# A change to a kernel

A Trainium2 kernel in raw Bass. Each change is traced through the code before it is run; then its result is given, and at the end why.

## The inputs

From the reference program:

~~~python
D_MODEL = 1024
BATCH = 1
SEQ = 512
DEPTH = 2
DEC_BATCH = 1
DEC_SEQ = 256
PAST_LEN = 128
N_META = 16
BLOCK = 128
WINDOW = 128
N_HEADS = 8
N_KV_HEADS = 2
GQA_GROUP = N_HEADS // N_KV_HEADS
HEAD_DIM = 64
Q_DIM = N_HEADS * HEAD_DIM
KV_DIM = N_KV_HEADS * HEAD_DIM
POOL_DIM = D_MODEL // 2
POOL_WINDOWS = (2, 4, 8, 16)
N_POOL_GROUPS = len(POOL_WINDOWS)
POOL_GROUP = POOL_DIM // N_POOL_GROUPS
IN_DIM = Q_DIM + 2 * KV_DIM + POOL_DIM
MIX_DIM = Q_DIM + POOL_DIM
N_FOURIER_GROUPS = 4
FOURIER_GROUP = D_MODEL // N_FOURIER_GROUPS
D_FF = 2816
N_EVEN = (DEPTH + 1) // 2
N_ODD = DEPTH // 2
EPS = 1e-6
NEG_INF = -1e30
kernel_name = "hybrid_bidir_swa_pool_fnet_encoder"
_drawn_inputs = setup_inputs
def setup_inputs(seed: int = 0) -> dict:
    key = jax.random.key(seed)
    ks = jax.random.split(key, 20)
    f32 = jnp.float32
    def nrm(k, shape, scale):
        return jax.random.normal(k, shape, f32) * scale
    def gain(k, shape):
        return 1.0 + 0.02 * jax.random.normal(k, shape, f32)
    return {
        "x_prompt": nrm(ks[0], (BATCH, SEQ, D_MODEL), 1.0),
        "x_sample": nrm(ks[1], (DEC_BATCH, DEC_SEQ, D_MODEL), 1.0),
        "meta_tokens": nrm(ks[2], (N_META, D_MODEL), 1.0),
        "norm_ffn1": gain(ks[3], (DEPTH, D_MODEL)),
        "ffn1_w_gate": nrm(ks[4], (DEPTH, D_MODEL, D_FF), D_MODEL ** -0.5),
        "ffn1_w_up": nrm(ks[5], (DEPTH, D_MODEL, D_FF), D_MODEL ** -0.5),
        "ffn1_w_down": nrm(ks[6], (DEPTH, D_FF, D_MODEL), D_FF ** -0.5),
        "norm_mix": gain(ks[7], (DEPTH, D_MODEL)),
        "w_in_ap": nrm(ks[8], (N_EVEN, D_MODEL, IN_DIM), D_MODEL ** -0.5),
        "attn_sink": nrm(ks[9], (N_EVEN, N_HEADS), 0.5),
        "pool_w": nrm(ks[10], (N_EVEN, N_POOL_GROUPS, POOL_GROUP, POOL_GROUP), POOL_GROUP ** -0.5),
        "pool_scale": gain(ks[11], (N_EVEN, POOL_DIM)),
        "w_out_ap": nrm(ks[12], (N_EVEN, MIX_DIM, D_MODEL), MIX_DIM ** -0.5),
        "w_out_fourier": nrm(ks[13], (N_ODD, D_MODEL, D_MODEL), D_MODEL ** -0.5),
        "norm_ffn2": gain(ks[14], (DEPTH, D_MODEL)),
        "ffn2_w_gate": nrm(ks[15], (DEPTH, D_MODEL, D_FF), D_MODEL ** -0.5),
        "ffn2_w_up": nrm(ks[16], (DEPTH, D_MODEL, D_FF), D_MODEL ** -0.5),
        "ffn2_w_down": nrm(ks[17], (DEPTH, D_FF, D_MODEL), D_FF ** -0.5),
        "norm_final": gain(ks[18], (D_MODEL,)),
    }
def setup_inputs(seed=0):
    import zlib
    import numpy as np
    out = dict(_drawn_inputs(seed))
    spreads = {}
    factors = {'norm_ffn1': 5.222,
     'norm_mix': 3.657,
     'attn_sink': 60.352,
     'pool_scale': 5.024,
     'norm_ffn2': 6.078,
     'norm_final': 8.391}
    for name, (base, spread) in spreads.items():
        noise = np.random.default_rng([zlib.crc32(name.encode()), seed]).standard_normal(out[name].shape)
        drawn = base * np.exp(spread * noise) if base else spread * noise
        out[name] = __import__('jax').numpy.asarray(drawn.astype(out[name].dtype))
    for name, factor in factors.items():
        out[name] = (out[name] * factor).astype(out[name].dtype)
    return out
~~~

## The kernel

This version passes the check below. Parts that the changes do not touch are left out, as marked.

~~~python
from contextlib import ExitStack
from dataclasses import dataclass
import numpy as np
import concourse.bass as bass
from concourse import mybir
from concourse.alu_op_type import AluOpType as ALU
P = 128
D_MODEL, D_FF, N_META = 1024, 2816, 16
L_PROMPT, L_SAMPLE = 512 + N_META, 256 + N_META
SEQS = ((0, L_PROMPT), (L_PROMPT, L_SAMPLE))
T = L_PROMPT + L_SAMPLE
TH = T // 2
KD = D_MODEL // P
KP = KD // 2
FF_TILES = D_FF // P
EPS = 1e-6
N_HEADS, HEAD_DIM, WINDOW = 8, 64, 128
POOL_WINDOWS = (2, 4, 8, 16)
NEG_INF = -1e30
PAD = 8
POOL_AT = (PAD, PAD + L_PROMPT + 2 * PAD)
POOL_W = T + 4 * PAD
ATT_TILES = [(s0, L, t, min(P, L - t)) for s0, L in SEQS for t in range(0, L, P)]
SCORES = 16
HEAD_ORDER = (0, 4, 1, 5, 2, 6, 3, 7)
ATT_ORDER = [3, 6, 1, 2, 0, 5, 4, 7]
END_ROWS = ATT_TILES[ATT_ORDER[-1]][3]
# ... lines 28 to 36 left out
UNITS = []
# ... lines 38 to 46 left out
NU = len(UNITS)
NQ = NU // 4
KEYS = 3 * P
FT = [(106, [0, 106, 212, 318, L_PROMPT - 106]), (92, [0, 92, L_SAMPLE - 92])]
FT_TILES = [(SEQS[s][0] + t, FT[s][0], s) for s in range(2) for t in FT[s][1]]
FOLD = [L // 2 + 2 for _, L in SEQS]
# ... lines 53 to 56 left out
NORMS = ("ffn1_0", "mix_0", "ffn2_0", "ffn1_1", "mix_1", "ffn2_1", "final")
# ... lines 58 to 60 left out
FFN_TOKENS = (
# ... lines 62 to 68 left out
CHUNK_AT = (0, 4, 8, 12, 16)
PLAIN_CHUNK = len(CHUNKS) - 1
# ... lines 71 to 75 left out
FORM_AT = {"B11": 0, "B21": 1, "B22": 2, "T1": 3, "T2": 4, "T3": 5, "N4": 6, "B12": 6}
# ... lines 77 to 88 left out
QUARTER = KP * P
QUARTER_AT = {"A11": 0, "A21": QUARTER, "A12": 2 * QUARTER, "A22": 3 * QUARTER}
NS = 6
# ... lines 92 to 94 left out
N_IN = 10
# ... lines 96 to 112 left out
END_PARTS = ((0, 512, N_META), (512, 256, S0 + N_META))
END_TILES = [n // P for _, n, _ in END_PARTS]
W_UNITS = []
# ... lines 116 to 118 left out
GU = [[0] * FF_TILES for _ in range(N_FFN)]
# ... lines 120 to 122 left out
WIN, WOUT, WF = [], [], []
# ... lines 124 to 137 left out
def plan_raw(what, cols, kind="raw"):
    load = plan_load(what, cols)
    LAST_UNIT[load] = len(W_UNITS)
    W_UNITS.append(Unit(kind, {kind: load}, 0, cols))
    return len(W_UNITS) - 1
def plan_strassen(what):
    of = {name: plan_load((*what, name), QUARTER) for name in ("A21", "A11", "A22", "A12")}
    first = len(W_UNITS)
# ... lines 146 to 156 left out
def plan_ffn(f):
# ... lines 158 to 168 left out
    for m in range(KD):
        DN[f][m] = len(W_UNITS)
        for part, k in enumerate(parts_of(CMAX)):
            if f == ENDING[0]:
                KEPT[len(W_UNITS)] = CMAX * P * m + parts_of(CMAX)[0] * P * part
            plan_raw(("rest", f, 2 * m + part), k * P)
def plan_square(name, first_units, blocks):
    for r in range(blocks):
        first_units.append(len(W_UNITS))
        for half in range(2):
# ... lines 179 to 185 stand in the diff
for _m in range(KD):
    WF.append(len(W_UNITS))
    _n = plan_load(("w_fourier", _m), FK * P)
    for _kind, _at, _cols in (("even", 0, 4 * P), ("raw", 8 * P, P), ("odd", 0, 4 * P)):
        if _kind != "raw":
            FOLD_AT[len(W_UNITS)] = len(FOLD_AT) + 1
# ... lines 192 to 260 left out
def build(nc, x, gains, sinks, ident_in, alibi_in, alibi_end_in, sink_end_in, edges_in, pool_w_in,
# ... lines 262 to 268 left out
    def scope(tensors):
        own = ExitStack()
        out = [own.enter_context(nc.sbuf_tensor(name, shape, dt)) for name, shape, dt in tensors]
        own.close()
        return out
    def sem(name):
        return ctx.enter_context(nc.semaphore(name))
    def as32(ap):
        return ap.bitcast(f32)
# ... lines 278 to 280 left out
    gain = sb("gain", [P, len(NORMS) * KD + 4])
    sink = sb("sink", [P, N_HEADS])
    ident = sb("ident", [P, P])
    ones = sb("ones", [P, P])
    minus_half = sb("minus_half", [P, KD])
    rstd = sb("rstd", [P, T])
    var = sb("var", [P, KD])
    rstd_tok = sb("rstd_tok", [P, KD])
    WL, XF, AC = NS * QUARTER, 7 * KP * TH, 7 * 2 * TH
# ... lines 290 to 295 left out
    (w_sum, _, xf32, _, act32, square_g, sum_sq_g) = scope([
        ("w_sum", [P, NS, QUARTER], f32),
        ("xfh32", [P, 7, KP, TH], f32), ("xf32", [P, 7, KP, TH], f32),
        ("acth32", [P, 7, 2, TH], f32), ("act32", [P, 7, 2, TH], f32),
        ("square_g", [P, T], f32), ("sum_sq_g", [P, T], f32)])
    (_, plain_hi_act, _, plain_lo_act) = scope([
        ("before_ph", [P, WL + 2 * XF], f32), ("plain_hi_act", [P, CMAX, T], f32r),
        ("fill_ph", [P, AC - CMAX * T], f32), ("plain_lo_act", [P, CMAX, T], f32r)])
    (_, plain_act_h32, _, plain_act) = scope([
        ("before_p32", [P, WL + 2 * XF], f32), ("plain_act_h32", [P, CMAX, T], f32),
        ("fill_p32", [P, AC - CMAX * T], f32), ("plain_act", [P, CMAX, T], f32)])
    (_, square_x1, square_x2, _, sum_sq_x, square_x0) = scope([
        ("before_sq", [P, WL + 5 * KP * TH], f32), ("square_x1", [P, T], f32), ("square_x2", [P, T], f32),
        ("fill_sq", [P, XF - 2 * T], f32), ("sum_sq_x", [P, T], f32), ("square_x0", [P, T], f32)])
    squares_x = (square_x0, square_x1, square_x2)
    (_, kept_hi, _, kept_lo) = scope([
        ("w_lo_k", [P, WL], f32),
        ("kept_hi", [P, KD * CMAX * P], f32r), ("fill_k", [P, XF - KD * CMAX * P], f32),
        ("kept_lo", [P, KD * CMAX * P], f32r)])
# ... lines 315 to 317 left out
    rest = 2 * XF - 2 * KD * T - projected - len(ATT_TILES) * P - 2 * (4 + END_KEYS) - 8 - 8 * END_ROWS
    (_, xn_hi, xn_lo, q_sb, k_sb, v_sb, u_pad, v_tok, alibi_end, sink_end, q_end, _, mx_hi, mx_lo) = scope([
        ("w_lo_m", [P, WL], f32),
        ("xn_hi", [P, KD, T], f32r), ("xn_lo", [P, KD, T], f32r),
        ("q_sb", [P, 4, T], f32), ("k_sb", [P, T], f32), ("v_sb", [P, T], f32),
        ("u_pad", [P, 4, POOL_W], f32), ("v_tok", [P, len(ATT_TILES), P], f32),
# ... lines 324 to 334 stand in the diff
        ("fill_pool", [P, 3 * T - 2 * POOL_W], f32), ("pool_w", [P, 4, P], f32),
        ("fill_alibi", [P, 5 * T - 4 * P], f32), ("alibi", [P, N_HEADS, 1 + KEYS], f32),
        ("edges", [P, 4, 2, 2, PAD], f32)])
# ... lines 338 to 351 left out
    (_, pd3_hi, pd3_lo, _, dft_hi, dft_lo) = scope([
        ("before_pd3", [P, WL + XF + 3 * KP * TH], f32),
        ("pd3_hi", [P, 2, NF], f32r), ("pd3_lo", [P, 2, NF], f32r),
        ("fill_dft", [P, XF - 3 * KP * TH - 4 * NF + 2 * AC + 3 * T + TH - DFT], f32),
        ("dft_hi", [P, 2, DCOL], f32r), ("dft_lo", [P, 2, DCOL], f32r)])
    pd_hi_of, pd_lo_of = (pd0_hi, pd1_hi, pd2_hi, pd3_hi), (pd0_lo, pd1_lo, pd2_lo, pd3_lo)
    banks = ctx.enter_context(nc.psum_tensor("banks", [P, 8, 512], f32))
    AUX, STAT = 6, 6
    SUM53, OWN2 = 2, 3
    def slot(s, cols=TH):
        return banks[:, 2 * s:2 * s + 2, 0:cols]
    def two(ap):
        return ap.rearrange("p (b t) -> p b t", b=2)
# ... lines 365 to 367 left out
    mix_in = sem("mix_in")
# ... lines 369 to 377 left out
    unit_done = sem("unit_done")
# ... lines 379 to 393 left out
    in_evac = sem("in_evac")
    out_added = sem("out_added")
    four_added = sem("four_added")
    t1_gained = sem("t1_gained")
    form_added = sem("form_added")
# ... lines 399 to 423 left out
        if NORM_FFN.get(NORMS[i]) in EARLY:
# ... lines 425 to 442 left out
    def table(r, cols, rows=P):
# ... lines 444 to 453 left out
        for half, bank_runs in enumerate(FFN_TOKENS[f]):
# ... lines 455 to 471 left out
    def _(sp):
# ... lines 473 to 492 left out
        for dst, src in ((sink, sinks), (ident, ident_in)):
# ... lines 494 to 503 left out
        for part, (_, n, t) in enumerate(END_PARTS):
            for m in range(KD):
                sp.wait_ge(y_done, part * KD + m + 1)
                sp.dma_start(y[:, m * T + t:m * T + t + n], h[:, m, t:t + n]).then_inc(y_out, 16)
        sp.wait_ge(y_out, 2 * 16 * KD)
    pad_done = sem("pad_done")
    pooled_done = sem("pooled_done")
    pool_chain = sem("pool_chain")
    v_tok_ps = sem("v_tok_ps")
    q_end_done = sem("q_end_done")
    v_tok_done = sem("v_tok_done")
    score_ps = sem("score_ps")
    score_done = sem("score_done")
    sink_set = sem("sink_set")
    prob_done = sem("prob_done")
    prob_t_ps = sem("prob_t_ps")
    prob_t_done = sem("prob_t_done")
    rden_done = sem("rden_done")
    norm_done = sem("norm_done")
# ... lines 523 to 528 stand in the diff
    yx_zero = sem("yx_zero")
    cd_ps = sem("cd_ps")
    cd_hi = sem("cd_hi")
    cd_done = sem("cd_done")
    yx_done = sem("yx_done")
    pd_ps = sem("pd_ps")
    pd_hi = sem("pd_hi")
# ... lines 536 to 548 left out
    def prob_of(x, j):
        part = prob_t[:, x.at % 2, x.side, j]
        if x.full:
            return part[..., x.head, :]
# ... lines 553 to 559 stand in the diff
    @block.gpsimd
    def _(pool):
        nc.gpsimd.memset(ones[:, :], 1.0).then_inc(setup_done, 1)
        nc.gpsimd.memset(minus_half[:, :], -0.5).then_inc(setup_done, 1)
# ... lines 564 to 582 left out
        def network(f, name):
            first = GU[f][0] + 8
# ... lines 585 to 593 left out
        for g, w in enumerate(POOL_WINDOWS):
# ... lines 595 to 599 left out
            src, dst, size = pool_a, pool_b, 2
            while size < w:
# ... lines 602 to 605 left out
                src, dst = dst, src
            ends = (POOL_AT[0] + L_PROMPT - PAD, POOL_AT[1] + L_SAMPLE - PAD)
            for side, (a, b) in enumerate((POOL_AT, ends)):
                part = src[:, a:b + PAD].rearrange("p c -> p c")
                for s, at in enumerate((a, b)):
                    last = nc.gpsimd.tensor_tensor(src[:, at:at + PAD], src[:, at:at + PAD],
                                                   edges[:, g, s, side, :], ALU.mult)
                    if not (side and s):
                        last.then_inc(pool_chain, 1)
                        chain[0] += 1
            then(last)
            a, b = POOL_AT[0], POOL_AT[1] + L_SAMPLE
            then(nc.gpsimd.tensor_scalar(dst[:, a:b], src[:, a:b], 1.0 / w, None, ALU.mult))
            nc.gpsimd.tensor_tensor(u[:, a:b], dst[:, a:b], u[:, a:b], ALU.subtract)\
                .then_inc(pooled_done, 1)
            pool.wait_ge(pooled_done, g + 1)
        network(1, "ffn2_0")
        network(2, "ffn1_1")
        pool.wait_ge(unit_done, WF[0])
        nc.gpsimd.memset(as32(yx_hi[:, :, :]), 0.0).then_inc(yx_zero, 1)
        nc.gpsimd.memset(as32(yx_lo[:, :, :]), 0.0).then_inc(yx_zero, 1)
        power(norm_of("mix_1"))
        pool.wait_ge(yx_zero, 2)
        def fold(m):
            for n in (WF[m], WF[m] + 2):
                u = W_UNITS[n]
                loaded(pool, u.of[u.kind])
                pool.wait_ge(unit_done, n - NS + 1)
                at = LOADS[u.of[u.kind]].at
                a, b = raw[:, at:at + 4 * P], raw[:, at + 4 * P:at + 8 * P]
                if u.kind == "even":
                    nc.gpsimd.tensor_tensor(w_sum[:, n % NS, :], a, b, ALU.add).then_inc(fold_done, 1)
                else:
                    nc.gpsimd.tensor_tensor(w_sum[:, n % NS, :], b, a, ALU.subtract).then_inc(fold_done, 1)
        cd = 0
        for kind, g in CD_ORDER:
            if kind == "cd":
                cd += 1
                pool.wait_ge(cd_done, 8 * cd)
                for (dst, src) in ((yx_hi, y_hi), (yx_lo, y_lo)):
                    for s, (rows, _) in enumerate(FT):
                        c = slice(0, 5) if s == 0 else slice(5, 8)
                        last = nc.gpsimd.tensor_copy(dst[0:rows, c, g:g + 1],
# ... lines 649 to 661 left out
    def _(act):
        A = nc.scalar
# ... lines 664 to 680 left out
        def weights_to(k, limit=N_UNITS):
            while made[0] < N_UNITS and HI_ORDER[made[0]] < limit and due(HI_ORDER[made[0]]) <= k + HI_AHEAD:
                weight_hi(HI_ORDER[made[0]])
                made[0] += 1
# ... lines 685 to 828 left out
        def ffn(f, norm_after):
            C = FFN_COLS[f]
# ... lines 831 to 921 left out
        for n, m in enumerate(TILES[0]):
            act.wait_ge(h_in[m], 16)
            norm_tile(0, m)
# ... lines 925 to 938 stand in the diff
            for c in (first, first + 1):
                u = 4 * q + c
                act.wait_ge(score_done, u + 1)
                A.activation(score_of(u, 0, 1 + k1 - k0), score_of(u, 0, 1 + k1 - k0), ACT.Exp,
                             bias=row_min[0:rows, q % 2, c:c + 1], scale=-1.0,
                             accum_out=row_sum[0:rows, q % 2, c:c + 1]).then_inc(prob_done, 1)
        def pooled_out(g):
            act.wait_ge(pool_ps, g + 1)
            sc = gain[:, len(NORMS) * KD + g:len(NORMS) * KD + g + 1]
            A.activation(two(u_pad[:, g, 0:T]), slot(2 + g % 2), ACT.Copy, scale=sc).then_inc(pool_even, 1)
        def prob_copy(u):
            x = UNITS[u]
            k0, k1 = keys_of(x.tile)
            act.wait_ge(prob_t_ps, u + 1)
            if x.at >= 2 and UNITS[u - 1].at < x.at:
                act.wait_ge(tile_out, x.at - 1)
            n = -(-(k1 - k0) // P)
            A.activation(prob_of(x, slice(0, n)),
                         banks[:, 4 + u % 2, 0:n * P].rearrange("p (j r) -> p j r", r=P)[:, :, 0:x.rows],
                         ACT.Copy).then_inc(prob_t_done, 1)
        def out_hi(at):
            s0, L, t, rows = ATT_TILES[ATT_ORDER[at]]
            act.wait_ge(tile_out, at + 1)
# ... lines 962 to 988 stand in the diff
            if m < KD - 1:
                norm_tile(norm_of("ffn2_0"), m)
        ffn(1, norm_of("ffn1_1"))
# ... lines 992 to 994 left out
        for kind, g in CD_ORDER:
            if kind == "cd":
                for i, (t0, rows, s) in enumerate(FT_TILES):
# ... lines 998 to 1000 left out
                    A.activation(y_hi[0:rows, g % 2, i, :], banks[0:rows, cd_bank(cd), 0:DCOL], ACT.Copy,
                                 scale=rstd_tok[0:rows, i:i + 1]).then_inc(cd_hi, 1)
# ... lines 1003 to 1023 left out
    def _(dve):
        V = nc.vector
# ... lines 1026 to 1048 left out
        def weights_to(k, limit=N_UNITS):
            while made[0] <= min(k + LO_AHEAD, limit - 1):
                while summed[0] <= min(made[0] - LO_AHEAD + SUM_AHEAD, limit - 1):
                    if W_UNITS[summed[0]].kind[0] == "S":
                        weight_sum(summed[0])
                    summed[0] += 1
                if made[0] not in LOW_AT:
                    weight_lo(made[0])
                made[0] += 1
# ... lines 1058 to 1078 left out
        def block_low(f, m):
            i, k = norm_of_ffn(f), m // 2
            dve.wait_ge(form_hi, block_at(f, m))
            for half, c, t, n in token_parts(f):
                at = FORM_AT[(("B11", "B12"), ("B21", "B22"))[m % 2][half]]
                last = V.scalar_tensor_tensor(xf_lo[:, at, k, c:c + n], h[:, m, t:t + n],
# ... lines 1085 to 1087 left out
        def t1_sum(f):
            first = FFN_TOKENS[f][0][0][0]
            for half, c, t, n in token_parts(f):
                if half:
                    last = V.tensor_tensor(xf32[:, FORM_AT["T1"], :, c:c + n], h[:, 0:KD:2, t:t + n],
                                           h[:, 0:KD:2, first + c:first + c + n], ALU.subtract)
            last.then_inc(form_added, 1)
        def t2_sum(f):
            i = norm_of_ffn(f)
            dve.wait_ge(t1_gained, GAINED_BEFORE[f] + 1)
            for k in range(KP):
                g = i * KD + 2 * k + 1
                for half, c, t, n in token_parts(f):
                    if half:
                        last = V.scalar_tensor_tensor(xf32[:, FORM_AT["T2"], k, c:c + n],
# ... lines 1103 to 1106 left out
        def less_t2(f, name):
# ... lines 1108 to 1112 left out
            for k in range(KP):
                m = 2 * k + (1 if name == "N4" else 0)
                out = n4[:, k, 0:C] if name == "N4" else xf32[:, FORM_AT[name], k, 0:C]
                last = V.scalar_tensor_tensor(out, h[:, m, t:t + C], gain[:, i * KD + m:i * KD + m + 1],
                                              xf32[:, FORM_AT["T2"], k, 0:C], ALU.mult, ALU.subtract)
            last.then_inc(form_added, 1)
        def form_low(f, name):
# ... lines 1120 to 1126 left out
            V.tensor_tensor(xf_lo[:, at, :, 0:C], source[:, :, 0:C], as32(xf_hi[:, at, :, 0:C]),
                            ALU.subtract).then_inc(form_ready, 1)
# ... lines 1129 to 1139 left out
        def pair_low(f, m):
            i, (k, odd) = norm_of_ffn(f), divmod(m, 2)
            g = gain[:, i * KD + m:i * KD + m + 1]
            t1, t2 = FORM_AT["T1"], xf32[:, FORM_AT["T2"], k, :]
            if f == 1:
                dve.wait_ge(out_added, m + 1)
            else:
                dve.wait_ge(down_added, (f - 1) * KD + m + 1)
            if odd:
                dve.wait_ge(t1_gained, GAINED_BEFORE[f] + k + 1)
                dve.wait_ge(form_ready, pair_form_at(f, k, "T1"))
                V.scalar_tensor_tensor(t2, h[:, m, TH:T], g, t2, ALU.mult, ALU.subtract).then_inc(form_added, 1)
                dve.wait_ge(form_added, pair_added_at(f, k, "T2"))
                for name, tile in (("T3", m - 1), ("N4", m)):
                    V.scalar_tensor_tensor(xf32[:, FORM_AT[name], k, :], h[:, tile, 0:TH],
                                           gain[:, i * KD + tile:i * KD + tile + 1], t2,
                                           ALU.mult, ALU.subtract).then_inc(form_added, 1)
                dve.wait_ge(form_hi, pair_form_at(f, k, "B22"))
                at = slice(FORM_AT["B21"], FORM_AT["B22"] + 1)
                V.scalar_tensor_tensor(xf_lo[:, at, k, :], two(h[:, m, :]), g, as32(xf_hi[:, at, k, :]),
                                       ALU.mult, ALU.subtract).then_inc(form_ready, 1)
                dve.wait_ge(form_hi, pair_form_at(f, k, "N4"))
                at = slice(FORM_AT["T2"], FORM_AT["N4"] + 1)
                V.tensor_tensor(xf_lo[:, at, k, :], xf32[:, at, k, :], as32(xf_hi[:, at, k, :]),
                                ALU.subtract).then_inc(form_ready, 1)
# ... lines 1165 to 1180 left out
        def variance(i):
            dve.wait_ge(stat_done, i + 1)
            if i == norm_of("mix_1"):
                for s, (rows, at) in enumerate(FT):
                    c = slice(0, 5) if s == 0 else slice(5, 8)
                    last = V.tensor_scalar(var[0:rows, c], banks[0:rows, STAT, c], 1.0 / D_MODEL,
                                           EPS, ALU.mult, ALU.add)
            else:
                last = V.tensor_scalar(var[0:100, :], banks[0:100, STAT, 0:KD], 1.0 / D_MODEL, EPS,
# ... lines 1190 to 1205 left out
        def add_to_h(f, m):
# ... lines 1207 to 1214 left out
            for half, c, t, n in parts:
                last = V.scalar_tensor_tensor(h[:, m, t:t + n], banks[:, 4 + 2 * (m % 2) + half, c:c + n],
                                              0.5, h[:, m, t:t + n], ALU.mult, ALU.add)
            return last
        def ffn(f, norm_before, norm_after):
            C = FFN_COLS[f]
# ... lines 1221 to 1515 left out
            norm_tile(0, m)
            if n in (1, 5):
                weights_to(n // 4 - 3)
# ... lines 1519 to 1555 stand in the diff
            k0, k1 = keys_of(x.tile)
            off = k0 - (ATT_TILES[x.tile][2] - P)
            if 4 * q == FULL_OFF[0]:
                dve.wait_ge(score_done, 4 * q)
                V.tensor_copy(alibi[:, :, P:P + 1], alibi[:, :, 0:1]).then_inc(sink_set, 1)
                dve.wait_ge(sink_set, 3)
            for c in range(4):
                u = 4 * q + c
                dve.wait_ge(score_ps, u + 1)
                if u >= SCORES:
                    dve.wait_ge(prob_t_ps, u - SCORES + 1)
                if x.full:
                    bias = alibi[0:rows, 4 * UNITS[u].side + UNITS[u].head]
                else:
                    bias = alibi_end[0:rows, UNITS[u].side]
                V.tensor_tensor_reduce(out=score_of(u, 0, 1 + k1 - k0),
                                       in0=banks[0:rows, u % 4, 0:1 + k1 - k0],
                                       in1=bias[:, off:off + 1 + k1 - k0], scale=1.0,
                                       scalar=bias[:, 0:1], op0=ALU.add, op1=ALU.min,
                                       accum_out=row_min[0:rows, q % 2, c:c + 1])\
                    .then_inc(score_done, 1)
        def norm_quad(q):
            rows = UNITS[4 * q].rows
            k0, k1 = keys_of(UNITS[4 * q].tile)
            dve.wait_ge(prob_done, 4 * q + 4)
            V.reciprocal(rden[0:rows, q % 2, :], row_sum[0:rows, q % 2, :]).then_inc(rden_done, 1)
            dve.wait_ge(rden_done, q + 1)
            for c in range(4):
                at = score_of(4 * q + c, 1, 1 + k1 - k0)
                V.tensor_scalar(at, at, rden[0:rows, q % 2, c:c + 1], None, ALU.mult)\
                    .then_inc(norm_done, 1)
        def tile_lo(at):
            s0, L, t, rows = ATT_TILES[ATT_ORDER[at]]
            dve.wait_ge(mix_hi_done, at + 1)
            V.tensor_tensor(mx_lo[:, 0:4, s0 + t:s0 + t + rows],
                            banks[:, 6 + at % 2, 0:4 * rows].rearrange("p (k r) -> p k r", k=4),
                            as32(mx_hi[:, 0:4, s0 + t:s0 + t + rows]),
                            ALU.subtract).then_inc(mix_ready, 1)
        def pooled_out(g):
# ... lines 1595 to 1627 stand in the diff
        for kind, g in CD_ORDER:
            if kind == "cd":
                for i, (t0, rows, s) in enumerate(FT_TILES):
                    dve.wait_ge(cd_hi, cd + 1)
                    V.scalar_tensor_tensor(y_lo[0:rows, g % 2, i, :], banks[0:rows, cd_bank(cd), 0:DCOL],
                                           rstd_tok[0:rows, i:i + 1], as32(y_hi[0:rows, g % 2, i, :]),
                                           ALU.mult, ALU.subtract).then_inc(cd_done, 1)
# ... lines 1635 to 1651 left out
        for m in range(KD):
# ... lines 1653 to 1655 left out
            for s0, L in SEQS:
                half = L // 2 + 1
# ... lines 1658 to 1667 left out
            for s0, L in SEQS:
                half = L // 2 + 1
                fwd, bwd = h[:, m, s0:s0 + half], h[:, m, s0 + half:s0 + L]
                V.tensor_tensor(fwd, odd[:, c0:c0 + half], fwd, ALU.add)
                last = V.tensor_tensor(bwd, bwd, odd[:, c0 + half - 2:c0:-1], ALU.subtract)
# ... lines 1673 to 1679 left out
    def _(pe):
        M = nc.tensor
# ... lines 1682 to 1686 left out
        def token_halves(bank, lhs, rhs_hi, rhs_lo, cols, first, last):
            for j, (a, b) in enumerate(((lhs[0], rhs_hi), (lhs[0], rhs_lo), (lhs[1], rhs_hi))):
                for half in range(2):
                    ins = M.matmul(banks[:, bank + half, 0:cols], a,
                                   b[:, half * cols:(half + 1) * cols],
                                   start=first and j == 0, stop=last and j == 2)
            return ins
        def weights(n, k, rows=P):
            cols = slice(k * P, (k + 1) * P)
            return w_hi_of(n)[0:rows, cols], w_lo_of(n)[0:rows, cols]
        def weights_ready(n):
            if n in LOW_AT:
                pe.wait_ge(w_hi_done, HI_AT[n])
                pe.wait_ge(low_made[n % NS], 16 * LOW_AT[n])
            else:
                pe.wait_ge(w_ready, LO_AT[n])
        def square_block(n, bank, x_hi, x_lo, before=None):
            for kt in range(KD):
                if kt % KP == 0:
                    weights_ready(n + kt // KP)
                if before:
                    before(kt)
                ins = token_halves(bank, weights(n + kt // KP, kt % KP), x_hi[:, kt, :], x_lo[:, kt, :],
                                   TH, kt == 0, kt == KD - 1)
                if kt % KP == KP - 1:
                    ins.then_inc(unit_done, 1)
# ... lines 1713 to 1742 left out
        def ffn(f, norm_before):
            C = FFN_COLS[f]
# ... lines 1745 to 1847 left out
            def ending(c):
                D = f * KD
                for step in range(2 * KD):
# ... lines 1851 to 1855 left out
                    c0, cols, _ = END_PARTS[part]
# ... lines 1857 to 1903 left out
            for m in range(KD):
# ... lines 1905 to 1910 left out
                for part, n_part in enumerate(parts_of(CMAX)):
# ... lines 1912 to 1919 left out
                    ins.then_inc(unit_done, 1)
        pe.wait_ge(setup_done, 3)
        for n in range(WARM_UP):
            M.matmul(banks[:, 7, 0:P], ones[:, :], ones[:, :], start=True, stop=True)
        ffn(0, norm_of("ffn1_0"))
# ... lines 1925 to 1934 stand in the diff
            k0, k1 = keys_of(x.tile)
            part = slice(64 * x.side, 64 * x.side + 64)
            if x.full:
                q = q_sb[part, x.head, s0 + t:s0 + t + rows]
            else:
                pe.wait_ge(q_end_done, 2)
                q = q_end[part, x.at - (len(ATT_TILES) - 2)].rearrange("p h r -> p (h r)")
            M.matmul(banks[0:x.rows, u % 4, 1:1 + k1 - k0], q,
                     k_sb[part, s0 + k0:s0 + k1], start=True, stop=True).then_inc(score_ps, 1)
        def transposes(u):
            x = UNITS[u]
            rows = x.rows
            k0, k1 = keys_of(x.tile)
            pe.wait_ge(norm_done, u + 1)
            if u >= 2:
                pe.wait_ge(prob_t_done, u - 1)
            for j in range((k1 - k0 + P - 1) // P):
                kr = min(P, k1 - k0 - j * P)
                ins = M.transpose(banks[0:kr, 4 + u % 2, j * P:j * P + rows],
                                  score_of(u, 1 + j * P, 1 + j * P + kr),
                                  ident[0:rows, 0:rows])
            ins.then_inc(prob_t_ps, 1)
        def times_v(at):
            i = ATT_ORDER[at]
            s0, L, t, rows = ATT_TILES[i]
# ... lines 1960 to 1966 stand in the diff
            tile0 = i - t // P + k0 // P
            for j in range(n):
                kr = min(P, k1 - k0 - j * P)
                for side in range(2):
                    part = slice(64 * side, 64 * side + 64)
                    p = prob_t[0:kr, at % 2, side, j].rearrange("p h r -> p (h r)")
                    ins = M.matmul(banks[part, 6 + at % 2, 0:4 * rows], v_tok[0:kr, tile0 + j, part],
                                   p[:, 0:4 * rows], start=j == 0, stop=j == n - 1)
# ... lines 1975 to 1980 stand in the diff
            M.matmul(banks[:, b + 1, 0:cut], pool_w[:, g, :], u_pad[:, g, PAD + TH:PAD + L_PROMPT],
# ... lines 1982 to 2009 stand in the diff
                pe.wait_ge(score_done, u - 2)
# ... lines 2011 to 2031 stand in the diff
        cd = pd = 0
        for kind, g in CD_ORDER:
            if kind == "cd":
                for i, (t0, rows, s) in enumerate(FT_TILES):
# ... lines 2036 to 2039 left out
                    for kt in range(2):
                        if i == 0:
                            pe.wait_ge(xn_ready, KD + 2 * g + kt + 1)
# ... lines 2043 to 2123 left out
        for s, (_, L) in enumerate(SEQS):
# ... lines 2125 to 2138 left out
    for s, (rows, starts) in enumerate(FT):
        L = SEQS[s][1]
# ... lines 2141 to 2157 left out
def kernel(**inputs):
# ... lines 2159 to 2169 left out
    sink_end = np.zeros((P, 4), np.float32)
# ... lines 2171 to 2176 left out
        n, _, cols = blocks.shape
# ... lines 2178 to 2196 left out
    w_out = columns(np.concatenate([heads, wo[512:]]), KD)
# ... lines 2198 to 2212 left out
    for name, value in arrays.items():
        value = np.ascontiguousarray(value)
        launched[name + "_dram"] = value
        args.append(nc.dram_tensor(name + "_dram", value.shape, mybir.dt.from_np(value.dtype),
                                   kind="ExternalInput").ap())
    args.append(nc.dram_tensor("y_dram", (P, KD * T), mybir.dt.float32, kind="ExternalOutput").ap())
# ... lines 2219 to 2223 left out
~~~

## The check

Each version is built for the chip and then run in the instruction-level simulator with its race detector on. The run must end, and the outputs must be finite and agree with the reference within bounds. A version can fail by a data race, a semaphore race, a deadlock, NaN or inf, wrong values, a read of memory that it has not written, or a refusal by the build. The simulator fills memory that was never written with NaN and refuses most reads of bytes that still belong to an earlier tile.

## Change 1, to the kernel above

~~~diff
--- before.py
+++ after.py
@@ -179,7 +179,18 @@
             plan_raw((name, 2 * r + half), QUARTER)
 plan_ffn(0)
 plan_square("w_in", WIN, N_IN)
-plan_square("w_out", WOUT, KD)
+OUT_BLOCKS = ((0, 1), (1, 1), (0, 0), (1, 0)) + tuple((m, half) for m in range(2, KD) for half in range(2))
+for _m, _half in OUT_BLOCKS:
+    WOUT.append(len(W_UNITS))
+    plan_raw(("w_out", 2 * _m + _half), QUARTER)
+def out_unit(m, half):
+    return WOUT[OUT_BLOCKS.index((m, half))]
+def out_done(m):
+    return max(out_unit(m, 0), out_unit(m, 1)) + 1
+def out_bank(m):
+    return 2 * m if m < 2 else 4 + 2 * (m % 2)
+def in_bank(r):
+    return 2 * (r % 2) if r < 8 else 4 + 2 * (r % 2)
 plan_ffn(1)
 plan_ffn(2)
 TABLES = [plan_load(("tables", _r), 1408) for _r in range(N_TABLE)]
@@ -324,11 +335,16 @@
         ("alibi_end", [P, 2, 4 + END_KEYS], f32), ("sink_end", [P, 8], f32),
         ("q_end", [P, 2, 4, END_ROWS], f32), ("fill_m", [P, rest], f32),
         ("mx_hi", [P, KD, T], f32r), ("mx_lo", [P, KD, T], f32r)])
-    (_, prob_t, score, row_min, row_sum, rden) = scope([
+    (_, prob_t, score) = scope([
         ("w_lo_a", [P, WL], f32),
         ("prob_t", [P, 2, 2, 3, 4, P], f32),
-        ("score", [P, SCORES, 1 + KEYS], f32), ("row_min", [P, 2, 4], f32), ("row_sum", [P, 2, 4], f32),
+        ("score", [P, SCORES, 1 + KEYS], f32)])
+    (_, score_first, row_min, row_sum, rden) = scope([
+        ("before_first", [P, WL + 2 * XF + 2 * KD * T + PAD], f32),
+        ("score_first", [P, 4, 280], f32), ("row_min", [P, 2, 4], f32), ("row_sum", [P, 2, 4], f32),
         ("rden", [P, 2, 4], f32)])
+    (_, u_low) = scope([
+        ("before_low", [P, WL + 2 * KD * T + 6 * T], f32), ("u_low", [P, 4, POOL_W], f32r)])
     (_, pool_a, pool_b, _, pool_w, _, alibi, edges) = scope([
         ("before_pool", [P, WL + 2 * XF + 4 * T], f32),
         ("pool_a", [P, POOL_W], f32), ("pool_b", [P, POOL_W], f32),
@@ -523,6 +539,8 @@
     tile_out = sem("tile_out")
     mix_hi_done = sem("mix_hi_done")
     mix_ready = sem("mix_ready")
+    pool_hi = sem("pool_hi")
+    pool_ready = sem("pool_ready")
     pool_ps = sem("pool_ps")
     pool_even = sem("pool_even")
     pool_odd = sem("pool_odd")
@@ -553,7 +571,7 @@
         return part.rearrange("p j h r -> p j (h r)" if isinstance(j, slice) else "p h r -> p (h r)")[..., 0:x.rows]
     FULL_OFF = [u for u, x in enumerate(UNITS) if x.full and ATT_TILES[x.tile][2] == 0]
     def score_of(u, a, b):
-        return score[0:UNITS[u].rows, u % SCORES, a:b]
+        return score_first[0:UNITS[u].rows, u, a:b] if u < 4 else score[0:UNITS[u].rows, u % SCORES, a:b]
     def keys_of(i):
         s0, L, t, rows = ATT_TILES[i]
         return max(0, t - P), min(L, t + 2 * P)
@@ -925,14 +943,6 @@
             if n in (1, 5):
                 weights_to(n // 4 - 4)
         ffn(0, norm_of("mix_0"))
-        for r in range(N_IN):
-            weights_to(WIN[r])
-            weights_to(WIN[r] + 1)
-        weights_to(WOUT[0])
-        for i, (s0, L, t, rows) in enumerate(ATT_TILES):
-            act.wait_ge(v_tok_ps, i + 1)
-            A.activation(v_tok[0:rows, i, :], banks[0:rows, 6 + i % 2, 0:P], ACT.Copy)\
-                .then_inc(v_tok_done, 1)
         def exp_pair(q, first):
             rows = UNITS[4 * q].rows
             k0, k1 = keys_of(UNITS[4 * q].tile)
@@ -962,27 +972,53 @@
             A.activation(mx_hi[:, 0:4, s0 + t:s0 + t + rows],
                          banks[:, 6 + at % 2, 0:4 * rows].rearrange("p (k r) -> p k r", k=4),
                          ACT.Copy).then_inc(mix_hi_done, 1)
-        pooled_out(0)
-        for q in range(NQ + 1):
+        def values_out():
+            at7 = banks[:, 7, :].rearrange("p (i c) -> p i c", i=4)
+            act.wait_ge(v_tok_ps, 1)
+            A.activation(v_tok[:, 0:4, :], banks[:, 6, :].rearrange("p (i c) -> p i c", i=4), ACT.Copy)\
+                .then_inc(v_tok_done, 1)
+            act.wait_ge(v_tok_ps, 2)
+            A.activation(v_tok[:, 5:7, :], at7[:, 1:3, :], ACT.Copy).then_inc(v_tok_done, 1)
+            A.activation(v_tok[0:END_ROWS, 4:8:3, :], at7[0:END_ROWS, 0:4:3, :], ACT.Copy).then_inc(v_tok_done, 1)
+        def pooled_hi(g):
+            act.wait_ge(pool_ps, 4)
+            act.wait_ge(pooled_done, 4)
+            act.wait_ge(pool_odd if g % 2 else pool_even, g // 2 + 1)
+            A.activation(mx_hi[:, 4 + g, :], u_pad[:, g, 0:T], ACT.Copy).then_inc(pool_hi, 1)
+        for r in range(N_IN):
+            weights_to(WIN[r])
+            weights_to(WIN[r] + 1)
+            if r == 6:
+                pooled_out(0)
+            elif r == 7:
+                pooled_out(2)
+            elif r == 8:
+                values_out()
+                pooled_hi(0)
+                pooled_hi(1)
+                exp_pair(0, 0)
+                exp_pair(0, 2)
+            elif r == 9:
+                pooled_hi(2)
+                pooled_hi(3)
+        weights_to(WOUT[0])
+        act.wait_ge(unit_done, WIN[N_IN - 1] + 2)
+        for u in range(4):
+            prob_copy(u)
+        for q in range(1, NQ + 1):
             for first in (0, 2):
                 if q < NQ:
                     exp_pair(q, first)
-                if q >= 1:
+                if q >= 2:
                     prob_copy(4 * (q - 1) + first)
                     prob_copy(4 * (q - 1) + first + 1)
-            if q == 0:
-                pooled_out(2)
             if q >= 4 and q % 2 == 0:
                 out_hi((q - 4) // 2)
         for at in range((NQ - 2) // 2, len(ATT_TILES)):
             out_hi(at)
-        for g in range(4):
-            if g == 1:
-                act.wait_ge(pool_odd, 2)
-            A.activation(mx_hi[:, 4 + g, :], u_pad[:, g, 0:T], ACT.Copy).then_inc(mix_hi_done, 1)
         for m in range(KD):
-            weights_to(WOUT[m])
-            weights_to(WOUT[m] + 1)
+            weights_to(WOUT[2 * m])
+            weights_to(WOUT[2 * m] + 1)
             if m == KD - 1:
                 weights_to(GU[1][0])
             act.wait_ge(out_added, m + 1)
@@ -1519,37 +1555,6 @@
         ffn(0, norm_of("ffn1_0"), norm_of("mix_0"))
         diagonal(norm_of("mix_0"))
         spread(norm_of("mix_0"))
-        for r in range(N_IN):
-            s = r % 2
-            dve.wait_ge(unit_done, WIN[r] + 2)
-            if r < 4:
-                cut = L_PROMPT - TH
-                V.tensor_tensor(u_pad[:, r, PAD:PAD + TH], banks[:, 2 * s, 0:TH], rstd[:, 0:TH],
-                                ALU.mult)
-                V.tensor_tensor(u_pad[:, r, PAD + TH:PAD + L_PROMPT], banks[:, 2 * s + 1, 0:cut],
-                                rstd[:, TH:L_PROMPT], ALU.mult)
-                V.tensor_tensor(u_pad[:, r, POOL_AT[1]:POOL_AT[1] + L_SAMPLE],
-                                banks[:, 2 * s + 1, cut:TH], rstd[:, L_PROMPT:T],
-                                ALU.mult).then_inc(in_evac, 1)
-            elif r < 6:
-                dst = v_sb if r == 4 else k_sb
-                V.tensor_tensor(two(dst[:, :]), slot(s), two(rstd[:, :]), ALU.mult)\
-                    .then_inc(in_evac, 1)
-            else:
-                V.scalar_tensor_tensor(two(q_sb[:, r - 6, :]), slot(s), -HEAD_DIM ** -0.5,
-                                       two(rstd[:, :]), ALU.mult, ALU.mult).then_inc(in_evac, 1)
-            weights_to(WIN[r] + 2)
-            weights_to(WIN[r] + 3)
-        dve.wait_ge(in_evac, N_IN)
-        for n, i in enumerate(ATT_ORDER[-2:]):
-            s0, L, t, rows = ATT_TILES[i]
-            V.tensor_copy(q_end[:, n, :, :], q_sb[:, :, s0 + t:s0 + t + rows]).then_inc(q_end_done, 1)
-        dve.wait_ge(mix_in, 80)
-        V.tensor_scalar(alibi[:, :, 0].rearrange("p (s h) -> p h s", s=2),
-                        sink[:, :].rearrange("p (h s) -> p h s", s=2), -1.0, None, ALU.mult).then_inc(sink_set, 1)
-        V.tensor_scalar(alibi_end[0:4 * END_ROWS, :, 0], sink_end[0:4 * END_ROWS, 0:2], -1.0, None, ALU.mult)\
-            .then_inc(sink_set, 1)
-        dve.wait_ge(sink_set, 2)
         def score_quad(q):
             x = UNITS[4 * q]
             rows = x.rows
@@ -1595,33 +1600,76 @@
             dve.wait_ge(pool_ps, g + 1)
             sc = gain[:, len(NORMS) * KD + g:len(NORMS) * KD + g + 1]
             V.tensor_scalar(two(u_pad[:, g, 0:T]), slot(2 + g % 2), sc, None, ALU.mult).then_inc(pool_odd, 1)
-        for q in range(NQ):
+        def sinks_in():
+            dve.wait_ge(mix_in, 80)
+            V.tensor_scalar(alibi[:, :, 0].rearrange("p (s h) -> p h s", s=2),
+                            sink[:, :].rearrange("p (h s) -> p h s", s=2), -1.0, None, ALU.mult).then_inc(sink_set, 1)
+            V.tensor_scalar(alibi_end[0:4 * END_ROWS, :, 0], sink_end[0:4 * END_ROWS, 0:2], -1.0, None, ALU.mult)\
+                .then_inc(sink_set, 1)
+            dve.wait_ge(sink_set, 2)
+        def pooled_lo(g):
+            dve.wait_ge(pool_hi, g + 1)
+            V.tensor_tensor(u_low[:, g, 0:T], u_pad[:, g, 0:T], as32(mx_hi[:, 4 + g, :]), ALU.subtract)\
+                .then_inc(pool_ready, 1)
+        for r in range(N_IN):
+            s = in_bank(r) // 2
+            dve.wait_ge(unit_done, WIN[r] + 2)
+            if r < 4:
+                cut = L_PROMPT - TH
+                V.tensor_tensor(u_pad[:, r, PAD:PAD + TH], banks[:, 2 * s, 0:TH], rstd[:, 0:TH],
+                                ALU.mult)
+                V.tensor_tensor(u_pad[:, r, PAD + TH:PAD + L_PROMPT], banks[:, 2 * s + 1, 0:cut],
+                                rstd[:, TH:L_PROMPT], ALU.mult)
+                V.tensor_tensor(u_pad[:, r, POOL_AT[1]:POOL_AT[1] + L_SAMPLE],
+                                banks[:, 2 * s + 1, cut:TH], rstd[:, L_PROMPT:T],
+                                ALU.mult).then_inc(in_evac, 1)
+            elif r < 6:
+                dst = v_sb if r == 4 else k_sb
+                V.tensor_tensor(two(dst[:, :]), slot(s), two(rstd[:, :]), ALU.mult)\
+                    .then_inc(in_evac, 1)
+            else:
+                V.scalar_tensor_tensor(two(q_sb[:, r - 6, :]), slot(s), -HEAD_DIM ** -0.5,
+                                       two(rstd[:, :]), ALU.mult, ALU.mult).then_inc(in_evac, 1)
+            weights_to(WIN[r] + 2)
+            weights_to(WIN[r] + 3)
+            if r == 5:
+                pooled_out(1)
+            elif r == 6:
+                pooled_out(3)
+            elif r == 7:
+                sinks_in()
+                score_quad(0)
+            elif r == 8:
+                norm_quad(0)
+                pooled_lo(0)
+                pooled_lo(1)
+        dve.wait_ge(in_evac, N_IN)
+        for n, i in enumerate(ATT_ORDER[-2:]):
+            s0, L, t, rows = ATT_TILES[i]
+            V.tensor_copy(q_end[:, n, :, :], q_sb[:, :, s0 + t:s0 + t + rows]).then_inc(q_end_done, 1)
+        for q in range(1, NQ):
             score_quad(q)
-            if q:
+            if q >= 2:
                 norm_quad(q - 1)
-            if q < 2:
-                pooled_out(2 * q + 1)
+            if q in (3, 6):
+                pooled_lo(1 + q // 3)
             if q >= 5 and q % 2 == 1:
                 tile_lo((q - 5) // 2)
         norm_quad(NQ - 1)
         for at in range((NQ - 4) // 2, len(ATT_TILES)):
             tile_lo(at)
-        for g in range(4):
-            dve.wait_ge(mix_hi_done, len(ATT_TILES) + g + 1)
-            V.tensor_tensor(mx_lo[:, 4 + g, :], u_pad[:, g, 0:T], as32(mx_hi[:, 4 + g, :]), ALU.subtract)\
-                .then_inc(mix_ready, 1)
         for m in range(KD):
             if m == KD - 1:
                 weights_to(GU[1][0])
                 add_square(norm_of("ffn2_0"), KD - 2)
-            dve.wait_ge(unit_done, WOUT[m] + 2)
-            V.tensor_tensor(two(h[:, m, :]), slot(2 + m % 2), two(h[:, m, :]), ALU.add)\
+            dve.wait_ge(unit_done, out_done(m))
+            V.tensor_tensor(two(h[:, m, :]), banks[:, out_bank(m):out_bank(m) + 2, 0:TH], two(h[:, m, :]), ALU.add)\
                 .then_inc(out_added, 1)
             if m < KD - 1:
-                weights_to(WOUT[m] + 2)
+                weights_to(WOUT[2 * m] + 2)
             norm_tile(norm_of("ffn2_0"), m)
             if m < KD - 1:
-                weights_to(WOUT[m] + 3)
+                weights_to(WOUT[2 * m] + 3)
         ffn(1, norm_of("ffn2_0"), norm_of("ffn1_1"))
         ffn(2, norm_of("ffn1_1"), norm_of("mix_1"))
         cd = pd = 0
@@ -1925,10 +1973,6 @@
         square_block(WIN[0], 0, xn_hi, xn_lo, lambda kt: pe.wait_ge(xn_ready, kt + 1))
         statistics(norm_of("mix_0"))
         square_block(WIN[1], 2, xn_hi, xn_lo, lambda kt: broadcast(norm_of("mix_0")) if kt == 4 else None)
-        for r in range(2, N_IN):
-            pe.wait_ge(in_evac, r - 1)
-            square_block(WIN[r], 2 * (r % 2), xn_hi, xn_lo)
-        pe.wait_ge(in_evac, N_IN)
         def scores(u):
             x = UNITS[u]
             s0, L, t, rows = ATT_TILES[x.tile]
@@ -1960,7 +2004,7 @@
             k0, k1 = keys_of(i)
             pe.wait_ge(prob_t_done, LAST_OF[at] + 1)
             if at == 0:
-                pe.wait_ge(pool_odd, 2)
+                pe.wait_ge(in_evac, N_IN)
             if at >= 2:
                 pe.wait_ge(mix_ready, at - 1)
             n = (k1 - k0 + P - 1) // P
@@ -1975,6 +2019,7 @@
             ins.then_inc(tile_out, 1)
         def pooled(g):
             cut, b = L_PROMPT - TH, 4 + 2 * (g % 2)
+            pe.wait_ge(pooled_done, g + 1)
             if g >= 2:
                 pe.wait_ge(pool_odd if g % 2 else pool_even, 1)
             M.matmul(banks[:, b, 0:TH], pool_w[:, g, :], u_pad[:, g, PAD:PAD + TH], start=True, stop=True)
@@ -1982,28 +2027,62 @@
                      start=True, stop=True)
             M.matmul(banks[:, b + 1, cut:TH], pool_w[:, g, :],
                      u_pad[:, g, POOL_AT[1]:POOL_AT[1] + L_SAMPLE], start=True, stop=True).then_inc(pool_ps, 1)
-        for b in range(4):
-            M.matmul(banks[:, b, 0:1], ident[:, :], u_pad[:, 0, POOL_W - PAD:POOL_W - PAD + 1], start=True, stop=True)
-        for u in range(4):
-            scores(u)
-        for i, (s0, L, t, rows) in enumerate(ATT_TILES):
-            if i >= 2:
-                pe.wait_ge(v_tok_done, i - 1)
-            M.transpose(banks[0:rows, 6 + i % 2, 0:P], v_sb[:, s0 + t:s0 + t + rows], ident[:, :])\
-                .then_inc(v_tok_ps, 1)
-        pe.wait_ge(pooled_done, 4)
-        pe.wait_ge(mix_in, 80)
-        pooled(0)
-        pe.wait_ge(score_done, 2)
-        scores(4)
-        scores(5)
-        pe.wait_ge(v_tok_done, len(ATT_TILES))
-        pooled(1)
+        def values_by_token():
+            pe.wait_ge(pool_odd, 2)
+            for i, (s0, L, t, rows) in enumerate(ATT_TILES):
+                ins = M.transpose(banks[0:rows, 6 + i // 4, i % 4 * P:i % 4 * P + P], v_sb[:, s0 + t:s0 + t + rows],
+                                  ident[:, :])
+                if i % 4 == 3:
+                    ins.then_inc(v_tok_ps, 1)
+        def among_in(r, kt):
+            if (r, kt) == (8, 3):
+                pe.wait_ge(in_evac, 8)
+                for b in range(4):
+                    M.matmul(banks[:, b, 0:1], ident[:, :], u_pad[:, 0, POOL_W - PAD:POOL_W - PAD + 1],
+                             start=True, stop=True)
+                for u in range(4):
+                    scores(u)
+            elif (r, kt) == (9, 4):
+                pe.wait_ge(in_evac, 9)
+                pe.wait_ge(score_done, 2)
+                scores(4)
+                scores(5)
+            elif (r, kt) == (9, 7):
+                transposes(0)
+                transposes(1)
+        for r in range(2, N_IN):
+            pe.wait_ge(in_evac, r - 1)
+            if r == 8:
+                pe.wait_ge(pool_even, 2)
+            elif r == 9:
+                pe.wait_ge(v_tok_done, 3)
+            square_block(WIN[r], in_bank(r), xn_hi, xn_lo, lambda kt, r=r: among_in(r, kt))
+            if r == 5:
+                pe.wait_ge(mix_in, 80)
+                pooled(0)
+                pooled(1)
+            elif r == 6:
+                pooled(2)
+                pooled(3)
+            elif r == 7:
+                values_by_token()
+        def out_half(m, half, first, last):
+            n = out_unit(m, half)
+            weights_ready(n)
+            for k in range(KP):
+                kt = KP * half + k
+                if half and m == 0:
+                    pe.wait_ge(pool_ready, k + 1)
+                x_lo = u_low[:, k, 0:T] if half else mx_lo[:, kt, :]
+                ins = token_halves(out_bank(m), weights(n, k), mx_hi[:, kt, :], x_lo, TH,
+                                   first and k == 0, last and k == KP - 1)
+            ins.then_inc(unit_done, 1)
+        transposes(2)
+        transposes(3)
+        pe.wait_ge(in_evac, N_IN)
         pe.wait_ge(score_done, 4)
         scores(6)
         scores(7)
-        pooled(2)
-        pooled(3)
         AHEAD = 8
         for u in range(AHEAD, NU + AHEAD, 2):
             if u < NU:
@@ -2011,21 +2090,27 @@
                 scores(u)
                 scores(u + 1)
             v = u - AHEAD
-            if v == 0:
-                pe.wait_ge(pool_even, 2)
-            transposes(v)
-            transposes(v + 1)
+            if v == NU - 4:
+                pe.wait_ge(score_done, NU - 2)
+                out_half(0, 1, True, False)
+            if v >= 4:
+                transposes(v)
+                transposes(v + 1)
             if v - 3 in LAST_OF:
                 times_v(LAST_OF.index(v - 3))
+        pe.wait_ge(score_done, NU)
+        out_half(1, 1, True, False)
         for at in range(len(ATT_TILES) - 2, len(ATT_TILES)):
             times_v(at)
         pe.wait_ge(prob_t_done, NU)
         pe.wait_ge(mix_ready, len(ATT_TILES))
-        for m in range(KD):
-            if m >= 2:
+        for m in range(2):
+            out_half(m, 0, False, True)
+        for m in range(2, KD):
+            if m >= 4:
                 pe.wait_ge(out_added, m - 1)
-            square_block(WOUT[m], 4 + 2 * (m % 2), mx_hi, mx_lo,
-                         lambda kt: pe.wait_ge(mix_ready, len(ATT_TILES) + 4) if m == 0 and kt == 4 else None)
+            out_half(m, 0, True, False)
+            out_half(m, 1, False, True)
         ffn(1, norm_of("ffn2_0"))
         ffn(2, norm_of("ffn1_1"))
         pe.wait_ge(table_done, 1)
~~~

### Trace

1. The hunks, in order.
- Planning: w_out units are reordered by `OUT_BLOCKS`; `WOUT` grows from 8 to 16 entries; `out_unit`, `out_done`, `out_bank` and `in_bank` are new.
- Scopes: `score_first`, `row_min`, `row_sum` and `rden` move past `mx_lo`; `u_low` is new.
- Semaphores `pool_hi` and `pool_ready` are new. `score_of` sends u<4 to `score_first`.
- ACT: projection work is mixed with `pooled_out`, `values_out`, `pooled_hi` and `exp_pair(0, *)`.
- DVE: evacuation is mixed with `score_quad(0)`, `norm_quad(0)` and `pooled_lo`. The out loop uses `out_done` and `out_bank`.
- PE: pooled, value, score and transpose work goes inside the projection. `out_half` replaces `square_block` for w_out, using banks 0-3 for m<2.

2. Offsets in fp32 words. T=800, TH=400, WL=6*512=3072, XF=7*4*400=11200, POOL_W=832. Relative to WL, xn covers 0..12800, q_sb 12800..16000, k_sb ends at 16800, v_sb at 17600, u_pad is 17600..20928. mx_hi starts at 22400 and mx_lo ends at 35200. `before_low` = WL+12800+4800, so u_low starts at 17600, exactly u_pad's bytes. The edges end at 22400+12808, and score_first starts there. Its 1120 words and 24 words of statistics end at 22400+13952. The dft scope ends at 22400+2*5600+2400+400 = 22400+14000, so this fits an existing extent.

3. Is a row of 280 enough? Unit 0 is tile 3 (t=384): keys 256..528, 272 plus the sink, 273. Closed.

4. Does the early score work hit live xn? prob_t and score cover 0..12304 of xn. Units 0-3 use score_first. `prob_copy(0)` follows `act.wait_ge(unit_done, WIN[N_IN - 1] + 2)`, and `score_quad(1)` follows `dve.wait_ge(in_evac, N_IN)`. Closed.

5. Projection banks. r<8 uses 0-3; r=8 uses 4,5 and r=9 uses 6,7. `pooled(0)` and `pooled(1)` use 4-7 after r=5. `pooled(2)` waits for pool_even 1 and `pooled(3)` for pool_odd 1. Values use 6 and 7 after pool_odd 2. r=8 waits for pool_even 2, r=9 for v_tok_done 3. Scores at (8,3) wait for in_evac 8. Transposes 0 and 1 into 4 and 5 come after in_evac 9. No overlap.

6. Value evacuation. Bank 6 holds tiles 0-3, all 128 rows. Bank 7 holds 4 (16 rows), 5, 6, 7 (16 rows). The reads 1:3 on 128 rows and 0:4:3 on 16 rows touch only written rows. Three increments meet the wait for 3.

7. Is there a cycle among PE, ACT and DVE? `score_quad(0)` on DVE in r=7 needs (8,3), which needs in_evac 8, already given. ACT's `exp_pair(0, *)` needs score_done 4. `norm_quad(0)` in r=8 needs prob_done 4. `transposes(0)` at (9,7) needs norm_done. ACT's next weights come after exp, which needs nothing from r=9. No cycle in the printed waits. LO_AHEAD is not printed, and `out_done(0)` = WOUT[0]+3 needs a third w_out unit made before the wait. The opening call `weights_to(n // 4 - 3)` with n=1 passes k=-3, useful only for a lead of at least 3. The third unit is then ready.

8. mx_hi tiles 4-7 lie on pool_a, pool_b and pool_w. `pooled_hi` waits for pool_ps 4 and pooled_done 4. mx_lo tiles 4-7 lie on alibi (22400+9600 on), still read by attention, which is why the low part goes to u_low. `pooled_lo(g)` follows pool_hi g+1 and writes the same addresses it reads. Closed at that moment.

9. Attention end. `out_half(0, 1, ...)` writes banks 0,1 after score_done 50, so units 48 and 49 are read. `out_half(1, 1, ...)` writes 2,3 after score_done 52. The half-0 calls continue with start False, and nothing writes banks 0-3 between. PE order is (0,1),(1,1),(0,0),(1,0),(2,0)..., the plan's order, so unit_done counts match. m=4 waits for out_added 3, m=2's bank. Closed.

10. How long must u_low live? `out_half(m, 1, ...)` reads `u_low[:, k, 0:T]` for every m, the last at m=7. In the old code u_pad was dead before the first w_out block, since DVE had written mx_lo 4-7 before PE passed kt 4. So 17600..20928 was free during the out loop and now is not. What writes there in that loop?

11. `xf32` begins at WL+XF, so form slot T2 (index 4) starts at 11200+4*1600 = 17600, u_low's first word. T3 (5) is at 19200, N4 (6) at 20800. `pair_low(f, m)` has the branch `if f == 1: dve.wait_ge(out_added, m + 1)`, so forms of ffn 1 are made from each h tile as the out loop adds it. For odd m it writes `t2 = xf32[:, FORM_AT["T2"], k, :]`, then xf32 T3 and N4, then xf_lo slots 4..6. For m=1, k=0 this is 17600..18000 (the first 400 words of u_low group 0), 19200..19600 and 20800..21200.

12. Is the call inside the loop? The body of norm_tile is left out. The DVE loop calls `norm_tile(norm_of("ffn2_0"), m)` for each m, and a per-tile wait on out_added m+1 has a use only there. If ffn 1 did not take that path, its squares would need a home. squares_x has sum_sq_x at WL+19200..20000 and square_x0 at 20000..20800, also inside u_low. square_g and sum_sq_g at 22400+11200..12800 were mx_lo tiles 6 and 7, live in the old loop, so the passing code could hardly have used them for this norm. The two printed candidates for this norm land on u_low.

13. Is there an order? DVE's m=1 work follows unit_done WOUT[0]+4 and out_added 2. PE then runs m=2 and m=3 with no wait on DVE except weights; m=4 waits for out_added 3, and then reads u_low again. No semaphore holds DVE until the last `out_half(7, 1, ...)`. The Trainium skill's overview says the engines run in parallel and unsynchronised access to one memory is a real hazard. The write and the m>=2 reads are unordered, and later reads would see form data as the low part.

14. Weighing. Banks, values, score placement and waits close. The one fault found is the lifetime of u_low, which outlives the region's free period and meets DVE's ffn 1 form (or square) writes in the out loop. The exact call site is unseen, but the printed out_added wait points to it. The race detector would meet it at m=1 or 2, before any output comparison. Forecast: a data race on u_low between DVE writes and PE reads.

Verdict before the run: it fails with a data race (chance of passing: 21 in 100).

### Result

The version failed with a data race.

~~~text
RaceCondition: Single-core race (core 0)
READ(u_low) without proper synchronization with prior op WRITE(xf32) which is Activation instruction #670, but this READ is only synchronized with Activation instructions through #668.
Prior Instruction I-4091 : ACT Activation wait:S[form_added]>=5 out=[dt.float32@xf32_set+6400:[[11200, 128], [1, 400]]] in=[dt.float32@xf32_set+6400:[[11200, 128], [1, 400]], 0, dt.float32@gain_set+16:[[60, 128], [1, 1]], 0] func=ActivationFunctionType.Copy  update:S[t1_gained]++1
Current Instruction I-20565 :  PE Matmult out=[dt.float32@banks_set+2048:[[4096, 128], [1, 400]]] in=[dt.float32r@u_low_set:[[3328, 128], [1, 400]], dt.float32r@w_hi_set+2560:[[3072, 128], [1, 128]]] start_tensor_calc=False stop_tensor_calc=False tile_size=(128, 128) tile_position=(0, 0) 
~~~

## Trying a fix

Steps 10 to 13 found it: `u_low` outlives its space. The prior write, ACT #670, fills `xf32_set+6400`, slot T2 at 17600, the first word of `u_low`; `gain_set+16` makes it tile 0 of `ffn2_0`. PE's unordered read goes to bank 4, so m is even and at least 2.

~~~diff
--- before.py
+++ after.py
@@ -1659,4 +1659,7 @@
         for at in range((NQ - 4) // 2, len(ATT_TILES)):
             tile_lo(at)
+        dve.wait_ge(pool_ready, 4)
+        V.tensor_copy(mx_lo[:, 4:KD, :], as32(u_low[:, :, 0:T])).then_inc(pool_ready, 1)
+        dve.wait_ge(pool_ready, 5)
         for m in range(KD):
             if m == KD - 1:
@@ -2074,5 +2077,7 @@
                 if half and m == 0:
                     pe.wait_ge(pool_ready, k + 1)
-                x_lo = u_low[:, k, 0:T] if half else mx_lo[:, kt, :]
+                if half and m == 2 and k == 0:
+                    pe.wait_ge(pool_ready, 5)
+                x_lo = u_low[:, k, 0:T] if half and m < 2 else mx_lo[:, kt, :]
                 ins = token_halves(out_bank(m), weights(n, k), mx_hi[:, kt, :], x_lo, TH,
                                    first and k == 0, last and k == KP - 1)
~~~

Of PE's out blocks only the two early ones now read `u_low`, and both precede the unit counted by `out_done(0)`, hence every `out_added`. The copy goes to `mx_lo` tiles 4 to 7 once attention has finished with `alibi`, where the passing version wrote them. The fifth `pool_ready` follows a wait for four. No space is added. The risk is a second fault, in left-out early writers of the form slots or in the weight lead. Chance of passing: 77 in 100.

The patched version passed the check.

The pass confirms that giving the blocks with m >= 2 their low part from `mx_lo` ends the race; the patched version was not run on a chip. This cures the fault and keeps the early blocks of m=0 and m=1. It gives up direct reads of `u_low` from m=2 on, and the copy holds DVE before its out loop. The final `dve.wait_ge(pool_ready, 5)` was not tested alone, so its need is not proven.

## Why change 1 failed

The rule, from the message and the Trainium skill's overview, is that unsynchronised engines touching one memory are a real hazard. The last read of a buffer laid over another engine's later output must be ordered before that write, as by a semaphore that counts the read and that the writer waits for, directly or through other engines.

The passing kernel read `mx_lo` tiles 4 to 7 throughout the out loop; DVE had finished with `u_pad` before its own out loop began. A chip can read form data as low parts (not run).

The trace in hindsight. The forecast before the first run was right. Steps 10 and 11 decided it: the longer life of `u_low` and T2 starting at the same word.

Step 14 names only DVE as the writer; the reported writer is Activation, whose line is left out of the printed code. The message does not contradict its "meet it at m=1 or 2": bank 4 leaves m=2, 4 or 6 for the read. If the left-out `norm_tile` makes each tile's forms in its own turn, `pair_low(1, 1)` waits for the reported `t1_gained` before DVE gives out_added 3, which PE awaits at m=4, so only m=2 is left. On the same condition step 13 is too wide in "the m>=2 reads are unordered": the reads from m=4 on come after DVE's m=1 writes and take the overwritten words. Step 10 is false in "dead before the first w_out block": the old wait stood inside that block, at `m == 0 and kt == 4`.

Step 12 rested on the left-out `norm_tile` body. The result settles that forms are made during the out loop. The squares it offered as the other candidate are not named. Step 7's third-unit readiness was inferred from a printed call, since `LO_AHEAD` is left out; it held, as the failing run reached bank 4's out block and the patched version ran to the end.

To carry over. When a change makes a buffer be read for longer, compute every alias of its words and check that each later write to them, on any engine, is ordered after the last read.
